# A change to a kernel

A Trainium2 kernel in Tile. Each change is traced through the code before it is run; then its result is given, and at the end why.

## The inputs

From the reference program:

~~~python
D_MODEL = 1024
BATCH = 1
SEQ = 1024
DEPTH = 1
HEAD_DIM = 64
CONV_CH = 256
CONV_WIDTH = 31
N_Q_HEADS = 12
N_KV_HEADS = 4
Q_PER_KV = N_Q_HEADS // N_KV_HEADS
NSA_WIDTH = N_Q_HEADS * HEAD_DIM
MIX_WIDTH = CONV_CH + NSA_WIDTH
KV_WIDTH = N_KV_HEADS * HEAD_DIM
CMP_LEN = 32
CMP_STRIDE = 16
CMP_HIDDEN = 256
SEL_BLOCK = 64
SEL_TOPK = 8
WINDOW = 512
Q_BLOCK = 64
N_BRANCH = 3
FORCED_BONUS = 1000.0
D_FF = -(-8 * D_MODEL // (3 * 256)) * 256
IN_COLS = 2 * CONV_CH + NSA_WIDTH + 6 * KV_WIDTH + N_BRANCH * N_Q_HEADS
EPS = 1e-6
kernel_name = "hymba_conformer_nsa_alibi_trunk"
_drawn_inputs = setup_inputs
def setup_inputs(seed: int = 0) -> dict:
    key = jax.random.key(seed)
    ks = jax.random.split(key, 20)
    f32 = jnp.float32
    def nrm(k, shape, scale):
        return jax.random.normal(k, shape, f32) * scale
    return {
        "x": nrm(ks[0], (BATCH, SEQ, D_MODEL), 1.0),
        "attn_norm": 1.0 + nrm(ks[1], (DEPTH, D_MODEL), 0.05),
        "w_in": nrm(ks[2], (DEPTH, D_MODEL, IN_COLS), D_MODEL ** -0.5),
        "conv_w": nrm(ks[3], (DEPTH, CONV_WIDTH, CONV_CH), CONV_WIDTH ** -0.5),
        "conv_b": nrm(ks[4], (DEPTH, CONV_CH), 0.01),
        "conv_ln_g": 1.0 + nrm(ks[5], (DEPTH, CONV_CH), 0.05),
        "conv_ln_b": nrm(ks[6], (DEPTH, CONV_CH), 0.01),
        "cmp_k_pe": nrm(ks[7], (DEPTH, CMP_LEN, HEAD_DIM), 0.1),
        "cmp_k_w1": nrm(ks[8], (DEPTH, CMP_LEN, HEAD_DIM, CMP_HIDDEN), (CMP_LEN * HEAD_DIM) ** -0.5),
        "cmp_k_w2": nrm(ks[9], (DEPTH, CMP_HIDDEN, HEAD_DIM), CMP_HIDDEN ** -0.5),
        "cmp_v_pe": nrm(ks[10], (DEPTH, CMP_LEN, HEAD_DIM), 0.1),
        "cmp_v_w1": nrm(ks[11], (DEPTH, CMP_LEN, HEAD_DIM, CMP_HIDDEN), (CMP_LEN * HEAD_DIM) ** -0.5),
        "cmp_v_w2": nrm(ks[12], (DEPTH, CMP_HIDDEN, HEAD_DIM), CMP_HIDDEN ** -0.5),
        "w_out": nrm(ks[13], (DEPTH, MIX_WIDTH, D_MODEL), MIX_WIDTH ** -0.5),
        "ffn_norm": 1.0 + nrm(ks[14], (DEPTH, D_MODEL), 0.05),
        "w_gate_up": nrm(ks[15], (DEPTH, D_MODEL, 2 * D_FF), D_MODEL ** -0.5),
        "w_down": nrm(ks[16], (DEPTH, D_FF, D_MODEL), D_FF ** -0.5),
        "final_norm": 1.0 + nrm(ks[17], (D_MODEL,), 0.05),
    }
def setup_inputs(seed=0):
    import zlib
    import numpy as np
    out = dict(_drawn_inputs(seed))
    spreads = {}
    factors = {'conv_b': 8.0,
     'conv_ln_g': 2.922,
     'conv_ln_b': 21.595,
     'cmp_k_pe': 38.743,
     'cmp_v_pe': 2.899}
    for name, (base, spread) in spreads.items():
        noise = np.random.default_rng([zlib.crc32(name.encode()), seed]).standard_normal(out[name].shape)
        drawn = base * np.exp(spread * noise) if base else spread * noise
        out[name] = jnp.asarray(drawn.astype(out[name].dtype))
    for name, factor in factors.items():
        out[name] = (out[name] * factor).astype(out[name].dtype)
    return out
~~~

## The kernel

This version passes the check below. Parts that the changes do not touch are left out, as marked.

~~~python
import itertools
import math
from contextlib import ExitStack, contextmanager
import numpy as np
import concourse.bass as bass
import concourse.tile as tile
from concourse import mybir
from concourse.masks import make_identity
from concourse._compat import with_exitstack
F32 = mybir.dt.float32
F32R = mybir.dt.float32r
AF = mybir.ActivationFunctionType
ALU = mybir.AluOpType
AX = mybir.AxisListType
PSUM = bass.MemoryType.PSUM
P = 128
T = 1024
DM = 1024
NT = T // P
KT = DM // P
CONV = 256
WIDTH = 31
HEADS = 12
GROUPS = 4
REP = HEADS // GROUPS
HD = 64
DFF = 2816
NF = DFF // P
EPS = 1e-6
SCALE = HD ** -0.5
BIG = 2.0 ** 96
BIG_C = 2.0 ** 104
CLAMP = 2.0 ** 90
FORCED = 1000.0
NEG = -1.0e30
C_Q = 2 * CONV
C_KC = C_Q + HEADS * HD
C_VC = C_KC + 256
C_KS = C_VC + 256
C_VS = C_KS + 256
C_KW = C_VS + 256
C_VW = C_KW + 256
C_G = C_VW + 256
WCH = 1096
def _slopes(n):
    def pow2(m):
        start = 2.0 ** (-8.0 / m)
        return [start ** (i + 1) for i in range(m)]
    c = 2 ** math.floor(math.log2(n))
    s = pow2(n) if c == n else pow2(c) + pow2(2 * c)[0::2][: n - c]
    return [float(v) for v in np.asarray(s, dtype=np.float32)]
SLOPES = _slopes(HEADS)
RATIO_B = 0.82
RATIO_C = 1.6
RATIO_D = 1.3
LEAD_C = 8.0
LEAD_D = -20.0
FIRST_B = 48
CMP_AT = (5, 8, 11, 14, 17, 20, 23, 25)
CMP_LAT = 3
CMP_PRE = 2
LEAD = 5.0
MIXLAT = 6.0
CMP_LAT2 = 2
TICK = 5.0
SLOW0 = 36
PACE_B = 4
ACCS = "zs"
# ... lines 69 to 71 left out
PACE_C = 0
CONV_LAG = 5.0
STAGE_GAPS = 5.0, 0.7, 10.0, 0.0
PIECES = 4
@with_exitstack
def tile_hymba(ctx: ExitStack, tc, x, attn_norm, w_in, conv_w, conv_b, conv_ln_g, conv_ln_b,
               cmp_k_pe, cmp_k_w1, cmp_k_w2, cmp_v_pe, cmp_v_w1, cmp_v_w2,
               w_out, ffn_norm, w_gate_up, w_down, final_norm, out):
    nc = tc.nc
    dve, act, pool, pe, sp = nc.vector, nc.scalar, nc.gpsimd, nc.tensor, nc.sync
    def open_pool(name, side):
        stack = ExitStack()
        return stack, stack.enter_context(tc.tile_pool(name=name, bufs=1, side=side, reuse_waits="tile"))
    cp = ctx.enter_context(tc.tile_pool(name="const", bufs=1, side="left"))
    wp = ctx.enter_context(tc.tile_pool(name="weights", bufs=3, side="left"))
    ps = ctx.enter_context(tc.tile_pool(name="psum", bufs=4, space=PSUM))
    BANKS = {"s": 2, "t": 3, "o": 1, "z": 2}
    ALL = "".join(c for k in range(3) for c in "stoz" if k < BANKS[c] and c != "z") + "zz"
    def bank(name, tag="z"):
        return ps.tile([P, 512], F32, tag=tag, name=name, bufs=BANKS[tag])
# ... lines 92 to 98 left out
    bias_d = tc.dram_tile([GROUPS, 16, 512], F32, name="bias_d")
    pc_d = tc.dram_tile([GROUPS, 4, P, 2 * REP * P], F32, name="pc_d")
    ident = cp.tile([P, P], F32, name="ident")
    make_identity(nc, ident)
    mhalf = cp.tile([P, 1], F32, name="mhalf")
    dve.memset(mhalf, -0.5)
    qsc = cp.tile([P, HEADS // 2], F32, name="qsc")
    for h in range(HEADS):
        pool.memset(qsc[(h % 2) * HD:(h % 2 + 1) * HD, h // 2:h // 2 + 1], -SCALE / SLOPES[h])
    slo = cp.tile([P, HEADS], F32, name="slo")
    for h in range(HEADS):
        pool.memset(slo[:, h:h + 1], SLOPES[h])
    gates = cp.tile([P, NT, 36], F32, name="gates")
    kc = cp.tile([P, GROUPS, 2, 64], F32R, name="kc")
    vcs = cp.tile([P, GROUPS, 2, HD], F32R, name="vcs")
    base = cp.tile([P, T + 384], F32, name="base")
    MM = 0.216
    def run(gen):
        for _ in gen:
            pass
    phase = [0, 0]
    lastpe = [None]
    def mm(*args, **kw):
        lastpe[0] = pe.matmul(*args, **kw)
    class Drive:
        def __init__(self):
            self.t, self.sides = 0.0, []
        def side(self, gen, at=0.0):
            self.sides.append([max(self.t, at), gen])
        def step(self, s):
            with tc.issue_after(lastpe[0].ins):
                d = next(s[1], None)
            if d is None:
                self.sides.remove(s)
            else:
                s[0] = self.t + d
        def run(self, main):
            for d in main:
                self.t += d
                for s in list(self.sides):
                    if s[0] <= self.t:
                        self.step(s)
        def rest(self):
            while self.sides:
                self.step(self.sides[0])
    def weave(main, fill, ratio, lead=0.0, slow=iter(())):
        due, tick = -lead, 0.0
        for d in main:
            due += d * (ratio[phase[0]] if isinstance(ratio, tuple) else ratio)
            while due > 0:
                d2 = next(fill, None)
                if d2 is None:
                    break
                if d2 < 0:
# ... lines 153 to 155 left out
            if ("conv", "in") in done and phase[1] >= SLOW0:
                tick += d
                while tick > TICK:
                    tick -= TICK
                    next(slow, None)
    class Feed:
        def __init__(self, loads, depth=3):
            self.loads, self.out, self.n, self.depth = loads, [], 0, depth
        def ahead(self, upto):
            while len(self.out) < min(upto, len(self.loads)):
                self.out.append(self.loads[len(self.out)]())
        def get(self, held=0):
            self.n += 1
            self.ahead(self.n - held + self.depth - 1)
            return self.out[self.n - 1]
    turn = [0, ACCS]
    def acc_bank(name):
        turn[0] += 1
        return bank(name, turn[1][turn[0] % len(turn[1])])
    pace = []
    def load_w(parts, a, b, eng=pool):
        raw = wp.tile([P, WCH], F32, tag="raw", name="w_raw", bufs=2)
        hi = wp.tile([P, WCH], F32R, tag="whi", name="w_hi")
        lo = wp.tile([P, WCH], F32R, tag="wlo", name="w_lo")
# ... lines 180 to 184 left out
        for c, src in parts:
            sp.dma_start(v[:, :, c:c + src.shape[-1]], src.rearrange("(k p) c -> p k c", p=P))
        act.copy(hi[:, :n], raw[:, :n])
        step = n // PIECES if eng is pool else n
        for c in range(0, n, step):
# ... lines 190 to 192 left out
    def split(hi, lo, src):
        return act.copy(hi, src), dve.tensor_sub(lo, src, hi.bitcast(F32))
    def norm_rows(dst, src, grow, p, tmp):
        ss = p.tile([P, 1], F32, tag="ss", name="ss", bufs=4)
        act.activation(tmp, src, AF.Square, accum_out=ss)
        rs = p.tile([P, 1], F32, tag="rs", name="rs", bufs=4)
        dve.tensor_scalar(rs, ss, 1.0 / DM, EPS, op0=ALU.mult, op1=ALU.add)
        pool.tensor_tensor(rs, rs, mhalf, op=ALU.pow)
        dve.scalar_tensor_tensor(dst, src, rs, grow, op0=ALU.mult, op1=ALU.mult)
        return rs
    def transpose_tile(src, hhi, hlo, col, tag="t"):
        for jj in range(2):
            b = bank("tp", tag)
            for k in range(4):
                pe.transpose(b[:, k * P:(k + 1) * P], src[:, (jj * 4 + k) * P:(jj * 4 + k + 1) * P], ident)
            b3 = b.rearrange("p (k t) -> p k t", k=4)
            done = split(hhi[jj][:, :, col:col + P], hlo[jj][:, :, col:col + P], b3)
        return done
    py_stack, py = open_pool("conv", "left")
    pm_stack, pm = open_pool("pm", "left")
    p1_stack, p1 = open_pool("p1", "left")
    p2_stack, p2 = open_pool("p2", "left")
    pa_stack, pa = open_pool("pa", "right")
    def a4(name):
        return pa.tile([P, DM], F32, tag="a4", name=name, bufs=3)
    def t3(shape, dt, name, bufs=3):
        return p1.tile(shape, dt, tag=name, name=name, bufs=bufs)
    def quarters(h, w):
        if h:
            return [pm.tile([P, 4, 512], F32R, tag=("act", "x1")[w], name="h1", bufs=2) for _ in range(2)]
        return [pa.tile([P, 4, 512], F32R, name=f"h0_{w}_{j}") for j in range(2)]
    hhi = [quarters(h, 0) for h in range(2)]
    hlo = [quarters(h, 1) for h in range(2)]
    def win_chunk(c0):
        return load_w([(0, w_in[0, :, c0:c0 + P])], KT, P)
    def value_loads(c0, g0, eng=pool):
        return [lambda kh=kh: load_w([(0, w_in[0, kh * 512:(kh + 1) * 512, c0:c0 + 256]),
                                      (256, w_in[0, kh * 512:(kh + 1) * 512, C_G + g0:C_G + g0 + 18])], 4, 274, eng)
                for kh in range(2)]
    def value_tile(ws, g0, dst, t):
# ... lines 233 to 242 left out
        vv = p1.tile([P, GROUPS, 2, HD], F32R, tag="vv", name="vv", bufs=2)
# ... lines 244 to 246 left out
    def value_gates(g0, hf):
        gt = gates[:, hf * 4:hf * 4 + 4, g0:g0 + 18]
        act.activation(gt, gt, AF.Exp, scale=-1.0)
        dve.tensor_scalar(gt, gt, 1.0, None, op0=ALU.add)
        dve.reciprocal(gt, gt)
    def values(feed, g0, dst, hf):
        ws = [feed.get(), feed.get(1)]
        for t in range(hf * 4, hf * 4 + 4):
            yield from value_tile(ws, g0, dst, t)
        value_gates(g0, hf)
    xts, head = [], []
    for t in range(6):
        if t < 4:
            if t % 2 == 0:
                x2 = pa.tile([P, 2, DM], F32, tag="xc", name="xt", bufs=2)
            xts.append(x2[:, t % 2, :])
        else:
            xts.append(p2.tile([P, DM], F32, tag="xt", name="xt", bufs=2))
# ... lines 265 to 273 left out
    for t in range(4):
# ... lines 275 to 277 left out
        if t == 1:
            x2 = pa.tile([P, 2, DM], F32, tag="xc", name="xt", bufs=2)
# ... lines 280 to 284 left out
    def late_rows():
        for t in range(4, 8):
            with tc.issue_after(rows_in[0].ins), tc.issue_after(rows_in[1].ins):
                late[:] = [norm_rows(xts[t], xts[t], grow, pa, a4("junk"))]
            yield 4.0
            transpose_tile(xts[t], hhi[1], hlo[1], (t % 4) * P)
# ... lines 291 to 300 left out
    cols = py.tile([P, P], F32, name="cols")
    dve.tensor_copy(cols, rt[:, :P])
    for c0, c1 in ((0, 2 * WIDTH), (2 * WIDTH + 2, 2 * WIDTH + 6)):
        dve.tensor_scalar(cols[:, c0:c1], rt[:, c0:c1], 0.5, None, op0=ALU.mult)
    cb = p1.tile([P, NT, 64], F32, name="cb")
    ft = p1.tile([P, NT, 16], F32, name="ft")
    def tables(late, gap):
# ... lines 308 to 310 left out
        yield gap
        pool.tensor_scalar(cb, cb, -15.5, None, op0=ALU.add)
        pool.affine_select(cb, cb, pattern=[[P, NT], [-16, 64]], compare_op=ALU.is_ge, fill=BIG_C,
                           base=-31, channel_multiplier=1)
# ... lines 315 to 344 left out
    def gemm_t(o, wh, wl, hf):
        n = 0
        for k in range(KT):
            for a, b in ((wh, hhi), (wl, hhi), (wh, hlo)):
                mm(o, a[:, k, :], b[hf][k // 4][:, k % 4, :], start=n == 0, stop=n == 3 * KT - 1)
                n += 1
                yield MM
    def project_d(feed, dst, row, halves, scaled=False):
        wh, wl = feed.get()
        for hf in halves:
            o = acc_bank("zo")
            yield from gemm_t(o, wh, wl, hf)
            zh = p1.tile([P, 512], F32R, tag="zh", name="zh", bufs=2)
            zl = p1.tile([P, 512], F32R, tag="zl", name="zl", bufs=2)
            if scaled:
                sc = qsc[:, row // P:row // P + 1]
                act.mul(zh, o, sc)
                dve.scalar_tensor_tensor(zl, o, sc, zh.bitcast(F32), op0=ALU.mult, op1=ALU.subtract)
            else:
                split(zh, zl, o)
            for i, z in ((0, zh), (1, zl)):
                sp.dma_start(dst[i, row:row + P, hf * 512:(hf + 1) * 512], z.bitcast(F32))
    def compress_in(feed, pe_col, out):
        ws = [feed.get(), feed.get(1)]
        xh = pa.tile([P, 8, GROUPS, 68], F32R, tag="xc", name="xh", bufs=2)
        xl = pa.tile([P, 8, GROUPS, 68], F32R, tag="xc", name="xl", bufs=2)
        for X in (xh, xl):
# ... lines 372 to 374 left out
        for hf in range(2):
            for m in range(2):
# ... lines 377 to 379 left out
                for g2 in range(2):
                    for l2 in range(2):
                        src = o[g2 * 64:(g2 + 1) * 64, :].rearrange("p (c j l) -> p j c l", j=8, l=2)[:, :, :, l2]
                        sl = slice(l2 * 64, (l2 + 1) * 64)
                        dh = xh[sl, :, m * 2 + g2, hf * 32:hf * 32 + 32]
                        dl = xl[sl, :, m * 2 + g2, hf * 32:hf * 32 + 32]
                        split(dh, dl, src)
        out.extend((xh, xl))
    def silu(u, th):
        act.activation(th, u, AF.Tanh)
        dve.scalar_tensor_tensor(u, th, 1.0, u, op0=ALU.add, op1=ALU.mult)
    def compress(xh, xl, feed, w2, tag, out):
        hs = [bank("h0", tag), bank("h1", tag)]
        n = 0
        for jc in range(4):
            wh, wl = feed.get()
            if jc == 1:
                w2r = pa.tile([P, 2, HD], F32, tag="w2r", name="w2r")
# ... lines 398 to 406 left out
        ah = pa.tile([P, 2, 256], F32R, tag="ah", name="ah")
        al = pa.tile([P, 2, 256], F32R, tag="al", name="al")
        for ht in range(2):
            bc = pa.tile([P, 1], F32, tag="bc", name="bc", bufs=2)
            dve.tensor_scalar(bc, hs[ht][:, 64:65], 0.5, None, op0=ALU.mult)
            af, th = [pa.tile([P, 256], F32, tag="af", name="af", bufs=2) for _ in range(2)]
            dve.tensor_scalar(af.rearrange("p (g n) -> p g n", g=GROUPS),
                              hs[ht][:, :264].rearrange("p (g n) -> p g n", g=GROUPS)[:, :, 0:64],
                              0.5, bc, op0=ALU.mult, op1=ALU.add)
            silu(af, th)
            split(ah[:, ht, :], al[:, ht, :], af)
        sp.dma_start(w2r, w2[0].rearrange("(t p) d -> p t d", p=P))
        w2h = pa.tile([P, 2, P], F32R, tag="w2h", name="w2h")
        w2l = pa.tile([P, 2, P], F32R, tag="w2l", name="w2l")
# ... lines 421 to 423 left out
    def compress_k(ah, al, w2h, w2l):
        o = bank("kc", "o")
        n = 0
        for ht in range(2):
            for a, b in ((w2h, ah), (w2l, ah), (w2h, al)):
                pe.matmul(o[:, :256], a[:, ht, :], b[:, ht, :], start=n == 0, stop=n == 5)
                n += 1
        split(kc[:, :, 0, :], kc[:, :, 1, :], o[:, :256].rearrange("p (g n) -> p g n", g=GROUPS))
    def compress_v(ah, al, w2h, w2l):
        o = bank("vc", "o")
        dup = pa.tile([P, 2, 2, GROUPS, 2, 64], F32R, tag="xc", name="dup", bufs=2)
# ... lines 435 to 447 left out
    tail = py.tile([P, 2, 30], F32, name="tail")
    pool.memset(tail, 0.0)
    def conv_loads():
        return [lambda c=c: win_chunk(c) for ct in range(2) for c in (CONV + ct * P, ct * P)]
    def conv_in(feed, hf, wide=False):
        y = py.tile([P, 2, 30 + 512], F32, tag="y", name="y")
        pool.tensor_copy(y[:, :, 0:30], tail)
        for ct in range(2):
# ... lines 456 to 460 left out
            sg = p1.tile([P, 512], F32, tag="zh", name="sg", bufs=2)
            act.activation(sg, os[0], AF.Tanh, scale=0.5)
            dve.scalar_tensor_tensor(y[:, ct, 30:], sg, 1.0, os[1], op0=ALU.add, op1=ALU.mult)
        if hf == 0:
            pool.tensor_copy(tail, y[:, :, 512:])
        ys[hf] = y
    ys = {}
    def conv_taps(hf):
        y = ys[hf]
        accs = [py.tile([P, 512], F32, tag="cacc", name="cacc", bufs=2) for _ in range(2)]
        for ct in range(2):
            ac = accs[ct]
            dve.tensor_scalar(ac, y[:, ct, 0:512], cols[:, ct:ct + 1], cols[:, 62 + ct:63 + ct], op0=ALU.mult,
                              op1=ALU.add)
            yield 0.0
            for w0 in range(1, WIDTH, 2):
                c2 = cols[:, 2 * w0 + ct:2 * w0 + ct + 3]
                if pace:
                    c2 = py.tile([P, 3], F32, tag="c2", name="c2", bufs=4)
                    pool.tensor_copy(c2, pace[-1])
                    pool.tensor_copy(c2, cols[:, 2 * w0 + ct:2 * w0 + ct + 3])
                for w in range(w0, w0 + 2):
                    c = 2 * (w - w0)
                    dve.scalar_tensor_tensor(ac, y[:, ct, w:w + 512], c2[:, c:c + 1], ac, op0=ALU.mult, op1=ALU.add)
                yield 0.0
        for _ in range(3):
            yield 0.0
        conv_accs[hf] = accs
    conv_accs = {}
    def conv_tail(hf):
        accs = conv_accs[hf]
        for q4 in range(4):
            t = hf * 4 + q4
            b = bank("cl", "t")
            for ct in range(2):
                pe.transpose(b[:, ct * P:(ct + 1) * P], accs[ct][:, q4 * P:(q4 + 1) * P], ident)
            st = py.tile([P, 6], F32, tag="st", name="st", bufs=2)
            dve.bn_stats(st, b[:, :256])
            mv = py.tile([P, 2], F32, tag="mv", name="mv", bufs=2)
            dve.bn_aggr(mv, st)
            rs = py.tile([P, 1], F32, tag="crs", name="crs", bufs=2)
            dve.tensor_scalar(rs, mv[:, 1:2], EPS, None, op0=ALU.add)
            pool.tensor_tensor(rs, rs, mhalf, op=ALU.pow)
            cn = py.tile([P, 256], F32, tag="cn", name="cn", bufs=2)
            dve.tensor_scalar(cn, b[:, :256], mv[:, 0:1], rs, op0=ALU.subtract, op1=ALU.mult)
            for _ in range(2):
                yield 0.0
            yield CONV_LAG
            b = bank("cm", "t")
            for ct in range(2):
                pe.transpose(b[:, ct * P:(ct + 1) * P], cn[:, ct * P:(ct + 1) * P], ident)
            cf, th = [py.tile([P, 2, P], F32, tag="cn", name="cf", bufs=2) for _ in range(2)]
            for ct in range(2):
                dve.tensor_scalar(cf[:, ct, :], b[:, ct * P:(ct + 1) * P], cols[:, 64 + ct:65 + ct],
                                  cols[:, 66 + ct:67 + ct], op0=ALU.mult, op1=ALU.add)
            silu(cf, th)
            m2 = [py.tile([P, 2, P], F32R, tag=f"m{i}", name="m2") for i in range(2)]
            split(m2[0], m2[1], cf)
            for i in range(2):
                sp.dma_start(mix_d[i, 0:256, t * P:(t + 1) * P].rearrange("(c p) t -> p c t", p=P), m2[i].bitcast(F32))
            yield 0.0
        done.add(("conv", hf))
    done = set()
    def cmp_stage(g, qt):
        i0 = qt * 2
        qc = t3([P, REP, 256], F32R, "qc", 1)
        for w in range(2):
            sp.dma_start(qc[w * 64:(w + 1) * 64].bitcast(F32),
                         q_d[w, g * 192:(g + 1) * 192, i0 * P:(i0 + 2) * P].rearrange("(r d) t -> d r t", d=HD))
        s = t3([P, 6, 64], F32, "cs", 2)
        s4 = s.rearrange("p (i r) n -> p i r n", r=REP)
        yield 0.0
        for il in range(2):
            sb = bank("sc", "s")
            for r in range(REP):
                pe.matmul(sb[:, r * P:(r + 1) * P], qc[:, r, il * P:(il + 1) * P], kc[:, g], start=True, stop=True)
            sb4 = sb[:, :384].rearrange("p (r c n) -> p r c n", r=REP, c=2)
            dve.tensor_tensor(s4[:, il], sb4[:, :, 0, :], cb[:, i0 + il, :].unsqueeze(1).to_broadcast([P, REP, 64]),
                              op=ALU.add)
            dve.tensor_tensor(s4[:, il], s4[:, il], sb4[:, :, 1, :], op=ALU.add)
        yield 0.7
        m = p1.tile([P, 6], F32, tag="cm", name="cm", bufs=3)
        dve.tensor_reduce(m, s, axis=AX.X, op=ALU.min)
        dve.tensor_scalar(m, m, CLAMP, None, op0=ALU.min)
        bm = p1.tile([P, 6], F32, tag="bm", name="bm", bufs=3)
        dve.tensor_tensor(bm.rearrange("p (i r) -> p i r", r=REP), m.rearrange("p (i r) -> p i r", r=REP),
                          slo[:, g * REP:(g + 1) * REP].unsqueeze(1).to_broadcast([P, 2, REP]), op=ALU.mult)
        l = p1.tile([P, 6], F32, tag="cl", name="cl", bufs=3)
        for u in range(6):
            act.activation(s[:, u, :], s[:, u, :], AF.Exp, scale=-SLOPES[g * REP + u % REP], bias=bm[:, u:u + 1],
                           accum_out=l[:, u:u + 1])
        dve.tensor_scalar(l, l, 1e-30, None, op0=ALU.max)
        dve.reciprocal(l, l)
        pool.tensor_tensor(s, s, l.unsqueeze(2).to_broadcast([P, 6, 64]), op=ALU.mult)
        pg = t3([P, 6, 64], F32, "pg", 2)
        gt = gates[:, i0:i0 + 2, g * 9:(g + 1) * 9].rearrange("p i (r b) -> p i r b", b=3)[:, :, :, 0]
        pool.tensor_tensor(pg.rearrange("p (i r) n -> p i r n", r=REP), s4,
                           gt.unsqueeze(3).to_broadcast([P, 2, REP, 64]), op=ALU.mult)
        yield None
        pct = t3([P, 3, 2, P], F32R, "pct", 2)
        pt = bank("pt", "t")
        for v in range(3):
            pe.transpose(pt[:, v * P:(v + 1) * P], pg[:, 2 * v:2 * v + 2, :], ident)
        yield 0.33
        pt3 = pt[:, :384].rearrange("p (v q) -> p v q", q=P)
        for e in range(2):
            src = pt3[e * 64:(e + 1) * 64]
            act.copy(pct[0:64, :, e, :], src)
            dve.tensor_sub(pct[64:128, :, e, :], src, pct[0:64, :, e, :].bitcast(F32))
        sp.dma_start(pc_d[g, qt], pct.bitcast(F32).rearrange("p v e q -> p (v e q)"))
        done.add(("pc", g, qt))
        if qt < 2:
            return
        im = p1.tile([P, 2, 64], F32, tag="im", name="im", bufs=2)
        pool.tensor_tensor(im, s4[:, :, 0, :], s4[:, :, 1, :], op=ALU.add)
        pool.tensor_tensor(im, im, s4[:, :, 2, :], op=ALU.add)
        ib = p1.tile([P, 2, 16], F32, tag="ib", name="ib", bufs=2)
        im4 = im.rearrange("p i (j n) -> p i j n", n=4)
        dve.tensor_reduce(ib, im4, axis=AX.X, op=ALU.add)
        dve.tensor_tensor(ib[:, :, 1:16], ib[:, :, 1:16], im4[:, :, 0:15, 3], op=ALU.add)
        dve.tensor_tensor(ib, ib, ft[:, i0:i0 + 2, :], op=ALU.add)
        us = p1.tile([P, 2, 16], F32, tag="us", name="us", bufs=4)
        for il in range(2):
            mx = p1.tile([P, 8], F32, tag="mx", name="mx", bufs=2)
            dve.max(mx, ib[:, il, :])
            dve.match_replace(us[:, il, :], mx, ib[:, il, :], 4.0 * NEG)
        dve.tensor_tensor(us, us, ib, op=ALU.is_equal)
        chosen[g].append(us)
        if qt == 3:
            yield None
            ut = bank("ut", "t")
            for v in range(4):
                pe.transpose(ut[0:16, v * P:(v + 1) * P], chosen[g][v // 2][:, v % 2, :], ident)
            bt = p1.tile([16, 512], F32, tag="bt", name="bt")
            yield 0.43
            dve.tensor_scalar(bt, ut[0:16, :], BIG, None, op0=ALU.mult)
            sp.dma_start(bias_d[g], bt)
            done.add(("bias", g))
    chosen = [[] for _ in range(GROUPS)]
    def attention(p, bufs, extra, ratio):
        parts = ((0, 1, 2, 3), (4, 5, 6, 7))
        steps = [(part, g, i, br) for part in range(2) for g in range(GROUPS) for i in parts[part] for br in (1, 0)]
        kt, vt, q2s, pcts, prs, accs, both = {}, {}, {}, {}, {}, {}, {}
        def size(st):
            i = st[2]
            return i + 1 if st[3] == 0 else min(i + 1, 5)
        def load_pair(g, i):
            q2 = p.tile([P, REP, 2 * P], F32R, tag="q", name="q2", bufs=bufs["q"])
            for w in range(2):
                sp.dma_start(q2[w * 64:(w + 1) * 64].bitcast(F32),
                             q_d[w, g * 192:(g + 1) * 192, i * P:(i + 2) * P].rearrange("(r d) t -> d r t", d=HD))
            for j in range(2):
                q2s[g, i + j] = [[q2[:, r, j * P:(j + 1) * P]] * 2 for r in range(REP)]
        def load(st):
            part, g, i, br = st
            hf = i // 4
            ns = parts[part][-1] + 1
            if i == parts[part][0]:
                assert not hf or (("kv", g // 2) in done and ("v", g // 2) in done)
                src = (ks_d, kw_d)[br]
                kk = p.tile([P, 2, T], F32R, tag=f"k{br}", name="kt", bufs=bufs["k"])[:, :, :ns * P]
                kf = kk.bitcast(F32)
                sl = src[:, g * 64:(g + 1) * 64, :ns * P].rearrange("w d t -> d w t")
                sp.dma_start(kf[0:64], sl)
                if br == 1 or not hf:
                    sp.dma_start(kf[64:128], sl)
                else:
                    sp.dma_start(kf[64:128, 0, :], sl[:, 0, :])
                    sp.dma_start(kf[64:80, 1, :], hot_d)
                kt[part, g, br] = kk
                vv = p.tile([P, NT, P], F32R, tag=f"v{br}", name="vt", bufs=bufs["v"])[:, :ns, :]
                sp.dma_start(vv.bitcast(F32), (vs_d, vw_d)[br][:ns * P, g, :].rearrange("(k p) d -> p k d", p=P))
                vt[part, g, br] = vv
            if br == 1 and not hf:
                if g == 0 and i == 0:
                    load_pair(g, 0)
                elif i == 1:
                    load_pair(g, 2)
                elif i == 3 and g + 1 < GROUPS:
                    load_pair(g + 1, 0)
            elif br == 1:
                cols_i = slice(i * P, (i + 1) * P)
                q2 = p.tile([P, 2, REP, P], F32R, tag="q", name="q2", bufs=bufs["q"])
                qf = q2.bitcast(F32)
                qs = [q_d[w, g * 192:(g + 1) * 192, cols_i].rearrange("(r d) t -> d r t", d=HD) for w in range(2)]
                sp.dma_start(qf[0:64, 0], qs[0])
                sp.dma_start(qf[64:128, 0], qs[1])
                sp.dma_start(qf[0:64, 1], qs[0])
                assert ("bias", g) in done
                il = i - 4
                sp.dma_start(qf[64:80, 1], bias_d[g, :, il * P:(il + 1) * P].unsqueeze(1).to_broadcast([16, REP, P]))
                q2s[g, i] = [[q2[:, w, r, :] for w in range(2)] for r in range(REP)]
        def load_pct(st):
            part, g, i, br = st
            assert ("pc", g, i // 2) in done
            pct = p.tile([P, REP * P], F32R, tag="pct2", name="pct", bufs=2)
            sp.dma_start(pct.bitcast(F32), pc_d[g, i // 2, :, (i % 2) * REP * P:(i % 2 + 1) * REP * P])
            pcts[g, i] = pct
        def scores(st, r):
            part, g, i, br = st
            hf = i // 4
            if r == 0:
                load(st)
            nk = size(st)
            k0 = i + 1 - nk
            n = nk * P
            cut = {5: 384, 7: 384}.get(nk, 512)
            edges = [0, n] if n <= 512 else [0, cut, n]
            if r == 0:
                prs[st] = [p.tile([P, REP], F32, tag="l3", name="l3", bufs=26)]
            l3 = prs[st][0]
            q2, kk_ = q2s[g, i][r], kt[part, g, br]
            if hf:
                pr = p.tile([P, T], F32, tag="pr", name="pr", bufs=bufs["pr"])
            else:
                if br == 1:
                    both[g, i, r] = p.tile([P, T], F32, tag="pr", name="pr", bufs=bufs["pr"])
                pr = both[g, i, r][:, (1 - br) * 512:(2 - br) * 512]
            m = 3.0e38
            dur = 0.0
            for a, e in zip(edges, edges[1:]):
                s = bank("s", "s")
                sv = s[:, :e - a]
                kk = slice(k0 * P + a, k0 * P + e)
                pe.matmul(sv, q2[0], kk_[:, 0, kk], start=True, stop=False)
                if br == 0 and hf:
                    pe.matmul(sv, q2[1][0:80], kk_[0:80, 1, kk], start=False, stop=True)
                else:
                    pe.matmul(sv, q2[0], kk_[:, 1, kk], start=False, stop=True)
                dur += 2 * max(0.107, (e - a) / 2400.0)
                mn = p.tile([P, 1], F32, tag="m", name="m", bufs=16)
                t0 = T if br and nk == 5 and a == 0 else T - n + a
                dve.tensor_tensor_reduce(pr[:, a:e], sv, base[:, t0:t0 + e - a], SLOPES[g * REP + r], m,
                                         ALU.add, ALU.min, mn)
                m = mn
            act.activation(pr[:, :n], pr[:, :n], AF.Exp, bias=m, scale=-1.0, accum_out=l3[:, r:r + 1])
            prs[st].append(pr)
            if r == REP - 1:
                pace.append(l3)
                dve.tensor_scalar(l3, l3, 1e-30, None, op0=ALU.max)
                dve.reciprocal(l3, l3)
                for r2 in range(REP):
                    x_ = prs[st][1 + r2][:, :n]
                    c = g * 9 + r2 * 3 + 1 + br
                    pool.tensor_scalar(x_, x_, l3[:, r2:r2 + 1], gates[:, i, c:c + 1], op0=ALU.mult, op1=ALU.mult)
            return dur
        def transposed(st, kk):
            pt = bank("pt", "t")
            for r in range(REP):
                pe.transpose(pt[:, r * P:(r + 1) * P], prs[st][1 + r][:, kk * P:(kk + 1) * P], ident)
            ph = p.tile([P, REP * P], F32R, tag="ph", name="ph", bufs=bufs["ph"])
            pl = p.tile([P, REP * P], F32R, tag="pl", name="pl", bufs=bufs["ph"])
            split(ph, pl, pt[:, :384])
            return ph, pl
        def product(st, kk, ph, pl):
            part, g, i, br = st
            nk = size(st)
            dur = 0.32
            if br == 1 and kk == 0:
                accs[g, i] = bank("o", "o")
                pe.matmul(accs[g, i][:, :384], vcs[:, g], pcts[g, i], start=True, stop=False)
                dur += 0.16
            o = accs[g, i]
            v = vt[part, g, br][:, i + 1 - nk + kk, :]
            last = br == 0 and kk == nk - 1
            pe.matmul(o[:, :384], v, ph, start=False, stop=False)
            pe.matmul(o[:, :384], v, pl, start=False, stop=last)
            if last:
                ou = p.tile([P, 384], F32, tag="ou", name="ou")
                act.copy(ou[64:128, :], o[64:128, :384])
                dve.tensor_tensor(ou[0:64, :], o[0:64, :384], ou[64:128, :], op=ALU.add)
                oh = p.tile([P, 384], F32R, tag="oh", name="oh")
                act.copy(oh[0:64, :], ou[0:64, :])
                pool.tensor_sub(oh[64:128, :], ou[0:64, :], oh[0:64, :].bitcast(F32))
                r0 = CONV + g * 192
                done.add(("mix", g, i))
                for w in range(2):
                    sp.dma_start(mix_d[w, r0:r0 + 192, i * P:(i + 1) * P].rearrange("(r d) t -> d r t", d=HD),
                                 oh[w * 64:(w + 1) * 64, :].bitcast(F32).rearrange("d (r t) -> d r t", r=REP))
            return dur
        LAG = 2
        room = bufs["pr"] // REP
        def fits(n, want):
            used = sum(1 if st[2] >= 4 else 0.5 for st in steps[max(n, 0):want + 1])
            return math.ceil(used) <= room
        cost = [size(st) * 0.97 * (1 + ratio[st[0]]) for st in steps]
        asked = 0
        pend = []
        for n in range(-1, len(steps)):
            phase[:] = [steps[max(n, 0)][0], n]
            want, ahead = n + 2, 0.0
            while want < len(steps) and fits(n, want) and ahead < LEAD:
                ahead += cost[want - 1]
                want += 1
            want = min(want, len(steps))
            todo = [(st, r) for st in steps[asked:want] for r in range(REP)]
            asked = max(asked, want)
            if n < 0:
                load_pct(steps[0])
            elif steps[n][3] and n + 2 < len(steps):
                load_pct(steps[n + 2])
            ts = range(size(steps[n])) if n >= 0 else []
            m = max(len(ts), 1)
            total, given = len(todo), 0
            for k in range(m):
# ... lines 766 to 781 left out
    def q_load(m):
        return lambda: win_chunk(C_Q + m * P)
    def kv_loads():
        return [lambda c=c, m=m: win_chunk(c + m * P) for m in range(2) for c in (C_KW, C_KS)]
    def kv_project(feed, hf):
        for m in range(2):
            for dst in (kw_d, ks_d):
                yield from project_d(feed, dst, m * P, (hf,))
    def stages_in(g):
        for qt in range(2):
            gaps = iter(STAGE_GAPS)
            for _ in cmp_stage(g, qt):
                yield next(gaps)
    def taps_in(n):
        taps = conv_taps(0)
        for _ in taps:
            yield n
    def in_turn(main, others, part):
        others = iter(others)
        for n, d in enumerate(main):
            yield d
            if n % part == part - 1:
                yield from next(others, ())
        for o in others:
            yield from o
    def w1_loads(w1):
        w1f = w1[0].rearrange("l d h -> (l d) h")
        return [lambda jc=jc: load_w([(0, w1f[jc * 512:(jc + 1) * 512, :])], 4, 256) for jc in range(4)]
    def mixed_in(a, b):
        return [ld for pair in itertools.zip_longest(a, b) for ld in pair if ld]
# ... lines 812 to 871 left out
    def ask(k, s):
        def go():
            while k and k not in done:
                next(fill)
            return next(s, None)
        return go
    def go_on(s):
        return lambda: next(s, None)
    def rest(s):
        def go():
            next(s, None)
            return sum(s, 0.0)
        return go
    stages = [(g, qt) for g in range(GROUPS) for qt in (2, 3)]
    extra = {}
    for (g, qt), at in zip(stages, CMP_AT):
        s = cmp_stage(g, qt)
        for dt, fn in ((-CMP_PRE, ask(("q", g) if qt > 1 else None, s)), (0, go_on(s)), (CMP_LAT, go_on(s)),
                       (CMP_LAT, go_on(s)), (CMP_LAT + CMP_LAT2, rest(s))):
            extra.setdefault(at + dt, []).append(fn)
    SETS = ((0, 1, 2, 3), (4, 5, 6, 7))
    x1s, h2, pools, acts = {}, {}, {}, {}
    def out_loads():
        return [lambda kq=kq, ch=ch, c=c: load_w(
            [(0, w_out[0, (kq * 4 + 2 * c) * P:(kq * 4 + 2 * c + 2) * P, ch * 512:(ch + 1) * 512])], 2, 512)
            for kq in range(2) for ch in range(2) for c in range(2)]
    def out_loads_k(p):
        def load(kt, ch):
            raw = p.tile([P, 512], F32, tag="oraw", name="o_raw")
            hi = p.tile([P, 512], F32R, tag="ohi", name="o_hi", bufs=2)
            lo = p.tile([P, 512], F32R, tag="olo", name="o_lo", bufs=2)
            sp.dma_start(raw, w_out[0, kt * P:(kt + 1) * P, ch * 512:(ch + 1) * 512])
            act.copy(hi, raw)
            for c in (0, 256):
                q = slice(c, c + 256)
                pool.tensor_sub(lo[:, q], raw[:, q], hi[:, q].bitcast(F32))
            return hi, lo
        return [lambda kt=kq * 4 + k, ch=ch: load(kt, ch) for kq in range(2) for ch in range(2) for k in range(4)]
    def ffn_loads(fp):
        return ([lambda c=c: load_w([(0, w_gate_up[0, :, c:c + P])], KT, P)
                 for f in (2 * fp, 2 * fp + 1) for c in (f * P, DFF + f * P)]
                + [lambda f=f: load_w([(0, w_down[0, f * P:(f + 1) * P, :])], 1, DM) for f in (2 * fp, 2 * fp + 1)])
    def set_in(si, p):
        acts[si] = p
        pairs = [p.tile([P, 2, DM], F32, tag="x1", name="x1", bufs=2) for _ in range(2)]
        x1s[si] = [pairs[j // 2][:, j % 2, :] for j in range(4)]
    def x_in(si, ch):
        h = slice(ch * 512, (ch + 1) * 512)
        for t, x1 in zip(SETS[si], x1s[si]):
            sp.dma_start(x1[:, h], x[0, t * P:(t + 1) * P, h])
    def set_norm(si, p):
        pools[si] = p
        h2[si] = [[p.tile([P, 4, 512], F32R, tag=f"h2{w}", name="h2", bufs=2) for _ in range(2)] for w in range(2)]
    def mixed(si, kq):
        return ("conv", si) in done and all(("mix", g, i) in done for g in range((2, GROUPS)[kq]) for i in SETS[si])
    def mix_in(si, kq, p, tag="act", tokens=True):
        assert mixed(si, kq)
        t0, n = SETS[si][0] * P, len(SETS[si]) * P
        mix = [p.tile([P, 4, n], F32R, tag=tag, name="mix", bufs=2) for _ in range(2)]
        src = [mix_d[w, kq * 512:(kq + 1) * 512, t0:t0 + n].rearrange("(k p) t -> p k t", p=P) for w in range(2)]
        for a, b in ((0, 1), (1, 2), (2, 4)):
            for w in range(2):
                if tokens:
                    sp.dma_start(mix[w][:, :, a * P:b * P].bitcast(F32), src[w][:, :, a * P:b * P])
                else:
                    sp.dma_start(mix[w][:, a:b, :].bitcast(F32), src[w][:, a:b, :])
        return mix
# ... lines 939 to 971 left out
    def load_row(row, vec):
        sp.dma_start(row, vec.partition_broadcast(P))
    def norm_space(p):
        a, b = [p.tile([P, 2, DM], F32, tag="act", name="rows", bufs=2) for _ in range(2)]
        return a[:, 0, :], (a[:, 1, :], b[:, 0, :], b[:, 1, :])
    def ffn_norm_in(si, tag):
        grow, xns = norm_space(acts[si])
        load_row(grow, ffn_norm[0])
        for t, x1 in enumerate(x1s[si]):
            xn = xns[t % 3]
            norm_rows(xn, x1, grow, pools[si], xn)
            yield 4.0
            transpose_tile(xn, h2[si][0], h2[si][1], t * P, tag)
            yield 0.9
    banks, splits = [0], []
    def next_bank(name, tags):
        banks[0] += 1
        return bank(name, tags[banks[0] % len(tags)])
    def act_split(aw, f2, af):
        splits[:] = split(aw[:, 0, f2, :], aw[:, 1, f2, :], af)
    def up_part(feed, sets, tags, aws):
        for f2 in range(2):
# ... lines 994 to 1006 left out
            for si in sets:
                af = pools[si].tile([P, 512], F32, tag="af", name="af", bufs=1 + si)
                act.activation(af, gu[si][0], AF.Silu)
                dve.tensor_tensor(af, gu[si][1], af, op=ALU.mult)
                act_split(aws[si], f2, af)
    def down_part(wd, sets, tags, aws, end=False):
# ... lines 1013 to 1028 left out
    def down_lead(wd, si, aws):
        def product(o, k, t, ch):
            wh, wl = wd[k]
            for n, (a, b) in enumerate(((0, wh), (0, wl), (1, wh))):
                pe.matmul(o, aws[si][:, a, k, t * P:(t + 1) * P], b[:, 0, ch * 512:(ch + 1) * 512],
                          start=k == 0 and n == 0, stop=k == 1 and n == 2)
                yield MM
        sums = [(t, ch) for t in range(len(x1s[si])) for ch in range(2)]
        for group in (sums[:6], sums[6:7], sums[7:]):
            os = [next_bank("dn", ALL) for _ in group]
            for k in range(2):
# ... lines 1040 to 1044 left out
    def new_aws(sets):
        return {si: acts[si].tile([P, 2, 2, 512], F32R, tag="act", name="aw", bufs=2) for si in sets}
    def ffn(feed, sets, tags):
        aws = new_aws(sets)
        yield from up_part(feed, sets, tags, aws)
        yield 3.0
        wd = [feed.get(), feed.get(1)]
        yield from down_part(wd, sets, tags, aws)
    def half(si, w, kh, th):
        return h2[si][w][kh][:, :, th * 256:(th + 1) * 256]
    def wino_terms(si, p, tmp):
        def val(w, kh, th):
            return half(si, w, kh, th).bitcast(F32)
        x, y = (tmp[:, i, :].rearrange("p (k t) -> p k t", k=4) for i in range(2))
        def term(src):
            h, l = [p.tile([P, 4, 256], F32R, tag="term", name="term", bufs=8) for _ in range(2)]
            split(h, l, src)
            return h, l
        def less(dst, src, kh, th):
            dve.tensor_sub(dst, src, val(0, kh, th))
            dve.tensor_sub(dst, dst, val(1, kh, th))
        def from_(dst, kh, th, src):
            dve.tensor_sub(dst, val(0, kh, th), src)
            dve.tensor_tensor(dst, dst, val(1, kh, th), op=ALU.add)
# ... lines 1069 to 1079 left out
    def cut(p, src, tag, n):
        h, l = [p.tile([P, src.shape[1], P], F32R, tag=tag + w, name="w_" + tag, bufs=n) for w in ("h", "l")]
        splits[:] = act.copy(h, src), dve.tensor_sub(l, src, h.bitcast(F32))
        return h, l
    def wino_raw(f, g, u):
        for r, c in ((g, f * P), (u, DFF + f * P)):
            sp.dma_start(r, w_gate_up[0, :, c:c + P].rearrange("(k p) c -> p k c", p=P))
        return g, u
    def wino_sums(raw, uraw, q):
        a11, a12, a21, a22 = raw[:, 0:4, :], raw[:, 4:8, :], uraw[:, 0:4, :], uraw[:, 4:8, :]
        def total(tag, op, a, b):
            s = q.tile([P, 4, P], F32, tag=tag, name="sum", bufs=2)
            dve.tensor_tensor(s, a, b, op=op)
            return s
        s1 = total("ohi", ALU.add, a21, a22)
        yield s1
        s2 = total("olo", ALU.subtract, s1, a11)
        yield s2
        yield total("ohi", ALU.subtract, a11, a21)
        yield total("olo", ALU.subtract, a12, s2)
    def wino_load(f, p, q, raws=None, sums=None):
        if raws is None:
            raw = wp.tile([P, WCH], F32, tag="raw", name="g_raw", bufs=2)[:, :KT * P]
            raws = wino_raw(f, raw.rearrange("p (k c) -> p k c", k=KT),
                            (p, last["p"])[f % 2 == 0].tile([P, KT, P], F32, tag="uraw", name="u_raw"))
# ... lines 1105 to 1107 left out
        w = []
        for s in sums or wino_sums(raw, uraw, q):
            w.append(cut(p, s, "s", 6))
        w1, w2, w3, w4 = w
# ... lines 1112 to 1114 left out
    def some(gen, n):
        for _ in range(n):
            if next(gen, None) is None:
                return
    def wino_up(ws, terms, aw, f2, down, p, tags, between):
        y, z, a = [next_bank(n, tags)[:, :256] for n in ("yy", "zz", "aa")]
        c22 = p.tile([P, 256], F32, tag="c", name="c22", bufs=2)
        def product(m, o, fresh):
            wh, wl = ws[m]
            hh, hl = terms[m]
            n = 0
            for k in range(4):
                for w, h in ((wh, hh), (wl, hh), (wh, hl)):
                    pe.matmul(o, w[:, k, :], h[:, k, :], start=fresh and n == 0, stop=n == 11,
                              skip_group_check=not fresh)
                    n += 1
        af = pd.tile([P, 512], F32, tag="af", name="af", bufs=2)
        product(0, y, True)
        act.copy(af[:, :256], y)
        product(1, z, True)
        act.copy(c22, z)
        some(down, between[0])
        product(2, y, False)
        act.copy(af[:, 256:], y)
        product(3, a, True)
        dve.tensor_tensor(af[:, :256], a, af[:, :256], op=ALU.add)
# ... lines 1141 to 1144 left out
        dve.tensor_tensor(af[:, 256:], z, af[:, 256:], op=ALU.add)
        act.activation(af, af, AF.Silu)
        some(down, between[2])
        product(6, y, False)
        dve.tensor_tensor(af[:, :256], y, af[:, :256], op=ALU.mult)
        dve.tensor_tensor(af[:, 256:], c22, af[:, 256:], op=ALU.mult)
        act_split(aw, f2, af)
        some(down, 6)
    @contextmanager
    def issue_after(those):
        with ExitStack() as stack:
            for that in those:
                stack.enter_context(tc.issue_after(that.ins))
            yield
    def wino_ffn(fps, p, terms, ahead, down, behind):
        loads = [lambda f=2 * fp + f2: wino_load(f, p, pd) for fp in fps for f2 in range(2)][1:]
        def down_load(f, own):
            if own:
                return load_w([(0, w_down[0, f * P:(f + 1) * P, :])], 1, DM, dve)
            raw = wp.tile([P, WCH], F32, tag="raw", name="d_raw", bufs=2)[:, :DM]
            sp.dma_start(raw, w_down[0, f * P:(f + 1) * P, :])
            return [x.rearrange("p (o k) c -> p o (k c)", o=1)
                    for x in cut(p, raw.rearrange("p (k c) -> p k c", c=P), "g", 2)]
# ... lines 1168 to 1181 left out
    def norm_out(si, t, ch):
        if "grow" not in last:
            last["grow"] = last["p"].tile([P, DM], F32, tag="term", name="grow", bufs=8)
# ... lines 1185 to 1187 left out
        if ch == 0:
            last["xn"] = p.tile([P, DM], F32, tag="term", name="xo", bufs=8)
            last["sq"] = p.tile([P, DM], F32, tag="term", name="sq", bufs=8) if end else last["xn"]
            last["ss"] = [p.tile([P, 1], F32, tag="fs", name="fs", bufs=8) for _ in range(2)]
        xn, ss = last["xn"], last["ss"]
        sq = act.activation(last["sq"][:, half], x1[:, half], AF.Square, accum_out=ss[ch])
        if tt == NT - 1 and ch == 1:
            with tc.issue_after(sq.ins):
                for t0, h, x0, r0 in last["late"]:
                    act.mul(x0[:, h], x0[:, h], r0)
                    sp.dma_start(out[0, t0 * P:(t0 + 1) * P, h], x0[:, h])
        if end:
            dve.tensor_tensor(xn[:, half], x1[:, half], grow[:, half], op=ALU.mult)
        if ch == 0:
            dve.tensor_scalar(ss[0], ss[0], 1.0 / DM, EPS, op0=ALU.mult, op1=ALU.add)
            return
        rs = p.tile([P, 1], F32, tag="rs", name="rs", bufs=4)
        dve.scalar_tensor_tensor(rs, ss[1], 1.0 / DM, ss[0], op0=ALU.mult, op1=ALU.add)
        pool.tensor_tensor(rs, rs, mhalf, op=ALU.pow)
        for c in range(2):
# ... lines 1208 to 1211 left out
            if end and c == 0:
                act.mul(xn[:, h], xn[:, h], rs)
            elif end:
                dve.tensor_scalar(xn[:, h], xn[:, h], rs, None, op0=ALU.mult)
            elif c == 0:
                act.mul(xn[:, h], x1[:, h], rs)
                pool.tensor_mul(xn[:, h], xn[:, h], grow[:, h])
            else:
                dve.scalar_tensor_tensor(xn[:, h], x1[:, h], rs, grow[:, h], op0=ALU.mult, op1=ALU.mult)
            sp.dma_start(out[0, tt * P:(tt + 1) * P, h], xn[:, h])
    last = {"late": []}
    feed = Feed(out_loads() + [ld for fp in range(NF // 2) for ld in ffn_loads(fp)])
    FT = ["z"]
# ... lines 1225 to 1247 left out
    def second(p):
        set_in(1, p)
        set_norm(1, p)
        yield from out_proj_k(Feed(out_loads_k(p), 2), 1, ALL[:6])
        yield from ffn_norm_in(1, "t")
    BUFS = dict(k=1, v=1, q=2, pr=9, ph=3)
    def conv_rest():
        yield from conv_taps(1)
        yield from conv_tail(1)
# ... lines 1257 to 1268 left out
    tmp = acts[1].tile([P, 2, DM], F32, tag="act", name="terms", bufs=2)
    last["p3"].close()
    p5_stack, last["p"] = open_pool("p5", "right")
    raws = wino_raw(2, base[:, :KT * P].rearrange("p (k c) -> p k c", k=KT),
                    last["p"].tile([P, KT, P], F32, tag="uraw", name="u_raw"))
    terms = wino_terms(1, last["p"], tmp)
    sums = list(wino_sums(*raws, pd))
    two = acts[0].tile([P, 2, DM], F32, tag="act", name="rows", bufs=2)
    load_row(two[:, 0, :], final_norm)
# ... lines 1278 to 1288 left out
    with issue_after([gone] + splits):
        ahead = [wino_load(2, p4, pd, raws, sums)]
    wd = [feed.get(), feed.get(1)]
    with tc.manual_schedule(engines={mybir.EngineType.PE}):
# ... lines 1293 to 1298 left out
_INS = ['x', 'attn_norm', 'w_in', 'conv_w', 'conv_b', 'conv_ln_g', 'conv_ln_b',
        'cmp_k_pe', 'cmp_k_w1', 'cmp_k_w2', 'cmp_v_pe', 'cmp_v_w1', 'cmp_v_w2',
        'w_out', 'ffn_norm', 'w_gate_up', 'w_down', 'final_norm']
_OUTS = [((1, 1024, 1024), 'float32')]
def kernel(**inputs):
# ... lines 1304 to 1310 left out
    for name in _INS:
        a = _np.ascontiguousarray(inputs[name])
        arrays[f"in_{name}_dram"] = a
        args.append(nc.dram_tensor(f"in_{name}_dram", a.shape, _mybir.dt.from_np(a.dtype), kind="ExternalInput").ap())
    for i, (shape, dtype) in enumerate(_OUTS):
        dt = _mybir.dt.from_np(_np.dtype(dtype))
        args.append(nc.dram_tensor(f"out_{i}_dram", shape, dt, kind="ExternalOutput").ap())
# ... lines 1318 to 1323 left out
~~~

## The check

Each version is built for the chip and then run in the instruction-level simulator with its race detector on. The run must end, and the outputs must be finite and agree with the reference within bounds. A version can fail by a data race, a semaphore race, a deadlock, NaN or inf, wrong values, a read of memory that it has not written, or a refusal by the build. The simulator fills memory that was never written with NaN and refuses most reads of bytes that still belong to an earlier tile. Tile gives a tile its slot at its first write; tiles of one tag take their slots in the order in which the code first writes them, while other ready work may be reordered; a deadlock over slots is found when the kernel is built.

## Change 1, to the kernel above

~~~diff
--- before.py
+++ after.py
@@ -541,16 +541,16 @@
         yield 0.7
         m = p1.tile([P, 6], F32, tag="cm", name="cm", bufs=3)
         dve.tensor_reduce(m, s, axis=AX.X, op=ALU.min)
-        dve.tensor_scalar(m, m, CLAMP, None, op0=ALU.min)
         bm = p1.tile([P, 6], F32, tag="bm", name="bm", bufs=3)
-        dve.tensor_tensor(bm.rearrange("p (i r) -> p i r", r=REP), m.rearrange("p (i r) -> p i r", r=REP),
-                          slo[:, g * REP:(g + 1) * REP].unsqueeze(1).to_broadcast([P, 2, REP]), op=ALU.mult)
+        dve.scalar_tensor_tensor(bm.rearrange("p (i r) -> p i r", r=REP), m.rearrange("p (i r) -> p i r", r=REP), CLAMP,
+                                 slo[:, g * REP:(g + 1) * REP].unsqueeze(1).to_broadcast([P, 2, REP]),
+                                 op0=ALU.min, op1=ALU.mult)
         l = p1.tile([P, 6], F32, tag="cl", name="cl", bufs=3)
         for u in range(6):
             act.activation(s[:, u, :], s[:, u, :], AF.Exp, scale=-SLOPES[g * REP + u % REP], bias=bm[:, u:u + 1],
                            accum_out=l[:, u:u + 1])
-        dve.tensor_scalar(l, l, 1e-30, None, op0=ALU.max)
         dve.reciprocal(l, l)
+        pool.tensor_scalar(l, l, 1e30, None, op0=ALU.min)
         pool.tensor_tensor(s, s, l.unsqueeze(2).to_broadcast([P, 6, 64]), op=ALU.mult)
         pg = t3([P, 6, 64], F32, "pg", 2)
         gt = gates[:, i0:i0 + 2, g * 9:(g + 1) * 9].rearrange("p i (r b) -> p i r b", b=3)[:, :, :, 0]
@@ -697,8 +697,8 @@
             prs[st].append(pr)
             if r == REP - 1:
                 pace.append(l3)
-                dve.tensor_scalar(l3, l3, 1e-30, None, op0=ALU.max)
                 dve.reciprocal(l3, l3)
+                pool.tensor_scalar(l3, l3, 1e30, None, op0=ALU.min)
                 for r2 in range(REP):
                     x_ = prs[st][1 + r2][:, :n]
                     c = g * 9 + r2 * 3 + 1 + br
~~~

### Trace

1. The diff, hunk by hunk.
- Hunk 1a (`cmp_stage`): the clamp of `m` (tag `cm`, [128,6]) and the multiply into `bm` (tag `bm`) become one `dve.scalar_tensor_tensor` with immediate `CLAMP` and broadcast `slo`.
- Hunk 1b (`cmp_stage`): `max(l, 1e-30)` before `dve.reciprocal(l, l)` is removed. `pool.tensor_scalar(l, l, 1e30, None, op0=ALU.min)` is added after it (tag `cl`, [128,6]).
- Hunk 2 (`scores`): the same swap on `l3` (tag `l3`, [128,3], bufs 26).
- No PSUM bank, DMA, pool size or tile count changes.

2. Hunk 1a, values. The old code gave `min(m, CLAMP) * slope`. The passing line `dve.scalar_tensor_tensor(sg...)` form, `(y[:, ct, 30:], sg, 1.0, os[1], op0=ALU.add, op1=ALU.mult)`, shows the order (in0 op0 scalar) op1 in1. The new line therefore yields `(m min CLAMP) * slo`, the same number. Does anything read `m` afterwards and expect it clamped? Its only reader was the `bm` line, so the unclamped `m` is harmless.

3. Hunk 1a, operands. Output and in0 are [128,2,3] fp32 in SBUF. In1 is `slo[:, 3g:3g+3]` broadcast to [128,2,3]; g=0 takes columns 0:3 and g=3 takes 9:12 of 12. All three start at partition 0, which meets the start-partition check in the Trainium skill, "VectorE: DVE Perf Modes". `m` is written by `dve.tensor_reduce(m, s, ...)` and `slo` by the memsets at the start. Whether the builder accepts a stride-0 second operand on this instruction the Trainium skill does not say; this stays a small build risk.

4. Hunk 1b: can `l` be exactly 0? The mask is
`pool.affine_select(cb, cb, pattern=[[P, NT], [-16, 64]], compare_op=ALU.is_ge, fill=BIG_C, base=-31, channel_multiplier=1)`.
An entry is kept where p + 128·t − 16·n − 31 ≥ 0.
- t=0, p=0..30, n=0: p − 31 < 0, and larger n is lower still. All 64 entries get `BIG_C` = 2^104.
- t=0, p=31: n=0 is kept.
- t=4 and t=7: n=0 gives at least 481, kept for every p.
Tokens 0..30 thus have no visible compressed block. The rest of `tables` is left out.

5. These rows run through `cmp_stage(g, 0)`, issued by `stages_in` with `for qt in range(2)`; its caller is among the lines left out. With i0=0, il=0, `s4[:, 0]` = score + `cb[:, 0, :]` + second score part. An ordinary score is lost against 2^104 in fp32, so s = 2^104 across the row. Then m = 2^104 and min with `CLAMP` gives 2^90, so bm = slope·2^90. The activation computes exp(−slope·2^104 + slope·2^90). The smallest slope is 2^-8, so the argument is about −2^96 or lower and the result is 0. `accum_out` gives l[p, u] = 0 for p=0..30, u=0..2, in every group g. The purpose of `CLAMP` below `BIG_C` is exactly this zero row.

6. With the guard gone, `dve.reciprocal(l, l)` now takes 0 and writes inf into 31×3 entries of the `cl` tile. The old code fed it 1e-30 and got a finite 1e30. Does the next line repair it? `min(inf, 1e30)` = 1e30, and `pool.tensor_tensor(s, s, l...)` gives 0·1e30 = 0. The final values equal the old ones, provided 1/0 is +inf. The inf still stands in SBUF between the two instructions, as the output of one and the input of the next. What the reciprocal returns for 0 the Trainium skill does not say. A NaN that survived `min` would spread through `pg` to the output.

7. Ordering of the added Pool instruction. The chain is DVE reciprocal, Pool `tensor_scalar` in place, then Pool `tensor_tensor` reading `l`. Both Pool instructions cover partitions 0..127 with no shift, so each core reads the 16 partitions it wrote itself. The cross-core warning in the Trainium skill, "GPSIMD Engine Reference", concerns another core's partitions. All accesses go through the tile `l`, so Tile records the dependencies. The removed DVE line carried the wait on ACT's `accum_out`, and the reciprocal inherits that as the first reader. `l` is SBUF, legal for Pool.

8. Hunk 2: can `l3` be 0? `act.activation(pr..., AF.Exp, bias=m, scale=-1.0, ...)` uses the running minimum `mn` of `pr`, starting from 3.0e38 with no clamp. At the minimum entry the argument is 0, so the sum is about 1 or more for every step: i=0 (nk=1), i=4 (nk=5), i=7 (nk=8). The reciprocal lies in (0, 1] and min with 1e30 leaves it unchanged. `pool.tensor_copy(c2, pace[-1])` reads `l3` as a tracked tile, and the next copy overwrites `c2`. No fault arises here.

9. Weighing. The inf of step 6 comes from the mask alone, so it appears on every schedule and for any input, in the first `cmp_stage(g, 0)`. The check counts NaN or inf on the way as well as in outputs. A build refusal of the broadcast operand (step 3) would come earlier but is only possible. A pass needs the transient inf to go unflagged until `min` removes it. The forecast is a failure by inf at `dve.reciprocal(l, l)`, or at the Pool line that reads it.

Verdict before the run: it produces NaN or inf (chance of passing: 27 in 100).

### Result

The version produced NaN or inf.

~~~text
NonfiniteError: cl_1496 has 93 nonfinite elements, 12.109375%
~~~

## Trying a fix

Steps 5 and 6 found this: `cl_1496` is the `l` tile, and 31×3 = 93 of its 128×6 = 768 elements are 12.109375%. A repair must make the zeros positive before `dve.reciprocal(l, l)`. Step 8 holds, so `l3` needs none.

~~~diff
--- before.py
+++ after.py
@@ -550,6 +550,6 @@
             act.activation(s[:, u, :], s[:, u, :], AF.Exp, scale=-SLOPES[g * REP + u % REP], bias=bm[:, u:u + 1],
                            accum_out=l[:, u:u + 1])
+        pool.tensor_scalar(l, l, 1e-30, None, op0=ALU.max)
         dve.reciprocal(l, l)
-        pool.tensor_scalar(l, l, 1e30, None, op0=ALU.min)
         pool.tensor_tensor(s, s, l.unsqueeze(2).to_broadcast([P, 6, 64]), op=ALU.mult)
         pg = t3([P, 6, 64], F32, "pg", 2)
~~~

The Pool `max` turns each zero sum into 1e-30 before the reciprocal, which then gives about 1e30, and the zero rows of `s` stay zero. The clamp still runs on Pool, as the change wanted, with no new tile. The chain now crosses ACT, Pool, DVE, Pool through the tracked tile `l`. What remains is a fault hidden behind the first: the Pool `min` on `l3`, or the altered order of work. Both look small. Chance of passing: 91 in 100.

The patched version passed the check.

The run passed, so the Pool floor ahead of `dve.reciprocal(l, l)` cures the fault: no zero is inverted. It also bears out step 8, since `l3` keeps the change's form and stayed finite. Given up is the cap after the reciprocal on `l`; the reciprocal now waits for a Pool instruction. Neither that floor nor the `l3` hunk was tested alone, and the patched version was not run on a chip.

## Why change 1 failed

The rule comes from the check and the message: a non-finite value in an intermediate tile that a later instruction reads can fail the run, finite outputs or not. Before the change, `dve.tensor_scalar(l, l, 1e-30, None, op0=ALU.max)` kept zero out of the reciprocal. The message names no instruction; likely the reciprocal or the Pool `min` that reads it.

If the chip returns +inf for 1/0, `min` with 1e30 restores a finite value and 0·1e30 = 0; harm on a chip is unsettled (not run).

The trace in hindsight. The forecast was right. Step 6 decided it, on the mask count of step 4 and the zero sum of step 5. The result settles step 3's doubt: the build accepted the broadcast `slo` operand on `scalar_tensor_tensor`. It settles step 9's in part: the non-finite `l` stopped the run, and 1/0 is non-finite in the simulator. The message does not state inf or NaN, nor whether the `min` had already run. Steps 4 and 5 rested partly on left-out lines of `tables` and the caller of `stages_in`; the count in the message bears them out. Step 8 leaned on the unprinted contents of `base`; the first run stopped too early to test it, but the patched version passed with no floor under `l3`, which confirms that `l3` has no zero there.

To carry over. When a floor on a softmax sum is moved from before a reciprocal to a cap after it, run the mask by hand for rows with no visible entry. If such a row sums to exactly 0, as it does here through the clamped bias, the simulator's reciprocal gives a non-finite value, and a cap placed after it did not save this run.
